# A change to a kernel

A Trainium2 kernel in Tile. Each change is traced through the code before it is run; then its result is given, and at the end why.

## The reference

~~~python
import jax, jax.numpy as jnp
from jax import lax
import numpy as np
D_MODEL = 1024
BATCH = 1
SEQ = 2048
DEPTH = 2
N_A_LAYERS = DEPTH // 2
N_B_LAYERS = DEPTH - N_A_LAYERS
LRU_WIDTH = D_MODEL * 3 // 2
LRU_BLOCKS = 16
LRU_BLOCK_W = LRU_WIDTH // LRU_BLOCKS
CONV_WIDTH = 4
LRU_C = 8.0
N_Q_HEADS = 16
N_KV_HEADS = 2
GROUP = N_Q_HEADS // N_KV_HEADS
HEAD_DIM = 64
ATT_WIDTH = N_Q_HEADS * HEAD_DIM
WINDOW = 128
BLOCK = 128
EPS = 1e-6
kernel_name = "yoco_rglru_swa_sink_alibi_trunk"
def rmsnorm(x, g):
    x32 = x.astype(jnp.float32)
    y = x32 * lax.rsqrt(jnp.mean(x32 * x32, axis=-1, keepdims=True) + EPS)
    return (y * g.astype(jnp.float32)).astype(x.dtype)
def causal_depthwise_conv(u, w, b):
    r = u.shape[-1]
    out = lax.conv_general_dilated(
        u, w.astype(u.dtype)[:, None, :], window_strides=(1,),
        padding=[(CONV_WIDTH - 1, 0)],
        dimension_numbers=("NWC", "WIO", "NWC"),
        feature_group_count=r)
    return out + b.astype(u.dtype)
def _linear_combine(c1, c2):
    a1, b1 = c1
    a2, b2 = c2
    return a1 * a2, a2 * b1 + b2
def rglru_layer(x, norm_g, w_in, conv_w, conv_b, wr, br, wi, bi, lam, w_out):
    bsz, seq, _ = x.shape
    h = rmsnorm(x, norm_g)
    u = h @ w_in
    xb, gate = u[..., :LRU_WIDTH], u[..., LRU_WIDTH:]
    xb = causal_depthwise_conv(xb, conv_w, conv_b)
    xs = xb.reshape(bsz, seq, LRU_BLOCKS, LRU_BLOCK_W)
    r = jax.nn.sigmoid((jnp.einsum('bshi,hij->bshj', xs, wr).reshape(bsz, seq, LRU_WIDTH) + br).astype(jnp.float32))
    i = jax.nn.sigmoid((jnp.einsum('bshi,hij->bshj', xs, wi).reshape(bsz, seq, LRU_WIDTH) + bi).astype(jnp.float32))
    log_a = -LRU_C * r * jax.nn.softplus(-lam.astype(jnp.float32))
    a = jnp.exp(log_a)
    b = jnp.sqrt(-jnp.expm1(2.0 * log_a)) * (i * xb.astype(jnp.float32))
    _, hs = lax.associative_scan(_linear_combine, (a, b), axis=1)
    y = hs.astype(x.dtype) * jax.nn.silu(gate)
    return x + y @ w_out
def sliding_window_sink_attention(q, k, v, sinks):
    bsz, seq = q.shape[0], q.shape[1]
    nb = seq // BLOCK
    qb = q.reshape(bsz, nb, BLOCK, N_KV_HEADS, GROUP, HEAD_DIM)
    def band(t):
        cur = t.reshape(bsz, nb, BLOCK, N_KV_HEADS, HEAD_DIM)
        prev = jnp.concatenate([jnp.zeros_like(cur[:, :1]), cur[:, :-1]], axis=1)
        return jnp.concatenate([prev, cur], axis=2)
    kb, vb = band(k), band(v)
    scale = HEAD_DIM ** -0.5
    s = jnp.einsum('bnqkgd,bnskd->bnkgqs', qb, kb).astype(jnp.float32) * scale
    qi = jnp.arange(BLOCK)[:, None] + BLOCK
    kj = jnp.arange(2 * BLOCK)[None, :]
    dist = qi - kj
    abs_k = jnp.arange(nb)[:, None, None] * BLOCK - BLOCK + kj[None]
    valid = (dist >= 0)[None] & (dist < WINDOW)[None] & (abs_k >= 0)
    slopes = jnp.exp2(-8.0 * jnp.arange(1, N_Q_HEADS + 1, dtype=jnp.float32) / N_Q_HEADS)
    slopes = slopes.reshape(N_KV_HEADS, GROUP)
    alibi = -slopes[:, :, None, None] * dist.astype(jnp.float32)[None, None]
    s = jnp.where(valid[None, :, None, None], s + alibi[None, None], -jnp.inf)
    sink = sinks.astype(jnp.float32).reshape(N_KV_HEADS, GROUP)[None, None, :, :, None, None]
    m = jnp.maximum(jnp.max(s, axis=-1, keepdims=True), sink)
    p = jnp.exp(s - m)
    denom = jnp.sum(p, axis=-1, keepdims=True) + jnp.exp(sink - m)
    p = (p / denom).astype(v.dtype)
    o = jnp.einsum('bnkgqs,bnskd->bnqkgd', p, vb)
    return o.reshape(bsz, seq, ATT_WIDTH)
def swa_layer(x, k, v, norm_g, w_in, q_norm_g, sinks, w_out):
    bsz, seq, _ = x.shape
    h = rmsnorm(x, norm_g)
    u = h @ w_in
    q, gate = u[..., :ATT_WIDTH], u[..., ATT_WIDTH:]
    q = rmsnorm(q.reshape(bsz, seq, N_Q_HEADS, HEAD_DIM), q_norm_g)
    o = sliding_window_sink_attention(q, k, v, sinks)
    y = o * jax.nn.silu(gate)
    return x + y @ w_out
def setup_inputs(seed: int = 0) -> dict:
    key = jax.random.key(seed)
    ks = jax.random.split(key, 20)
    nA, nB, R, D = N_A_LAYERS, N_B_LAYERS, LRU_WIDTH, D_MODEL
    f32 = jnp.float32
    nrm = lambda k, shape, s: jax.random.normal(k, shape, f32) * s
    x = jax.random.normal(ks[0], (BATCH, SEQ, D), f32)
    a_norm_g = 1.0 + nrm(ks[1], (nA, D), 0.02)
    a_w_in = nrm(ks[2], (nA, D, 2 * R), D ** -0.5)
    a_conv_w = nrm(ks[3], (nA, CONV_WIDTH, R), CONV_WIDTH ** -0.5)
    a_conv_b = nrm(ks[4], (nA, R), 0.01)
    a_gate_r_w = nrm(ks[5], (nA, LRU_BLOCKS, LRU_BLOCK_W, LRU_BLOCK_W), LRU_BLOCK_W ** -0.5)
    a_gate_r_b = nrm(ks[6], (nA, R), 0.01)
    a_gate_i_w = nrm(ks[7], (nA, LRU_BLOCKS, LRU_BLOCK_W, LRU_BLOCK_W), LRU_BLOCK_W ** -0.5)
    a_gate_i_b = nrm(ks[8], (nA, R), 0.01)
    a8 = jax.random.uniform(ks[9], (nA, R), f32, 0.9, 0.999)
    a0 = a8 ** (1.0 / LRU_C)
    a_lambda = jnp.log(a0) - jnp.log1p(-a0)
    a_w_out = nrm(ks[10], (nA, R, D), R ** -0.5)
    kv_norm_g = 1.0 + nrm(ks[11], (D,), 0.02)
    w_kv = nrm(ks[12], (D, 2 * N_KV_HEADS * HEAD_DIM), D ** -0.5)
    k_norm_g = 1.0 + nrm(ks[13], (HEAD_DIM,), 0.02)
    b_norm_g = 1.0 + nrm(ks[14], (nB, D), 0.02)
    b_w_in = nrm(ks[15], (nB, D, 2 * ATT_WIDTH), D ** -0.5)
    q_norm_g = 1.0 + nrm(ks[16], (nB, HEAD_DIM), 0.02)
    sinks = nrm(ks[17], (nB, N_Q_HEADS), 0.5)
    b_w_out = nrm(ks[18], (nB, ATT_WIDTH, D), ATT_WIDTH ** -0.5)
    return {"x": x, "a_norm_g": a_norm_g, "a_w_in": a_w_in, "a_conv_w": a_conv_w,
            "a_conv_b": a_conv_b, "a_gate_r_w": a_gate_r_w, "a_gate_r_b": a_gate_r_b,
            "a_gate_i_w": a_gate_i_w, "a_gate_i_b": a_gate_i_b, "a_lambda": a_lambda,
            "a_w_out": a_w_out, "kv_norm_g": kv_norm_g, "w_kv": w_kv, "k_norm_g": k_norm_g,
            "b_norm_g": b_norm_g, "b_w_in": b_w_in, "q_norm_g": q_norm_g, "sinks": sinks,
            "b_w_out": b_w_out}
def reference(x, a_norm_g, a_w_in, a_conv_w, a_conv_b, a_gate_r_w, a_gate_r_b,
              a_gate_i_w, a_gate_i_b, a_lambda, a_w_out, kv_norm_g, w_kv, k_norm_g,
              b_norm_g, b_w_in, q_norm_g, sinks, b_w_out):
    bsz, seq, _ = x.shape
    k = v = None
    for layer in range(DEPTH):
        if layer < N_A_LAYERS:
            l = layer
            x = rglru_layer(x, a_norm_g[l], a_w_in[l], a_conv_w[l], a_conv_b[l],
                            a_gate_r_w[l], a_gate_r_b[l], a_gate_i_w[l], a_gate_i_b[l],
                            a_lambda[l], a_w_out[l])
            if layer == N_A_LAYERS - 1:
                kv = rmsnorm(x, kv_norm_g) @ w_kv
                kv = kv.reshape(bsz, seq, 2, N_KV_HEADS, HEAD_DIM)
                k = rmsnorm(kv[:, :, 0], k_norm_g)
                v = kv[:, :, 1]
        else:
            l = layer - N_A_LAYERS
            x = swa_layer(x, k, v, b_norm_g[l], b_w_in[l], q_norm_g[l], sinks[l], b_w_out[l])
    return x
_drawn_inputs = setup_inputs
def setup_inputs(seed=0):
    import zlib
    import numpy as np
    out = dict(_drawn_inputs(seed))
    spreads = {}
    factors = {'a_norm_g': 5.232,
     'a_gate_r_b': 8.0,
     'a_gate_i_b': 8.0,
     'kv_norm_g': 8.0,
     'k_norm_g': 8.0,
     'b_norm_g': 8.0,
     'q_norm_g': 8.0,
     'sinks': 64.0}
    for name, (base, spread) in spreads.items():
        noise = np.random.default_rng([zlib.crc32(name.encode()), seed]).standard_normal(out[name].shape)
        drawn = base * np.exp(spread * noise) if base else spread * noise
        out[name] = __import__('jax').numpy.asarray(drawn.astype(out[name].dtype))
    for name, factor in factors.items():
        out[name] = (out[name] * factor).astype(out[name].dtype)
    return out
~~~

## The kernel

This version passes the check below. Parts that the changes do not touch are left out, as marked.

~~~python
import itertools
import math
from contextlib import ExitStack
import numpy as np
import concourse.bass as bass
import concourse.tile as tile
from concourse import mybir
from concourse.masks import make_identity
from concourse._compat import with_exitstack
F32 = mybir.dt.float32
F16 = mybir.dt.float16
BF16 = mybir.dt.bfloat16
I32 = mybir.dt.int32
U32 = mybir.dt.uint32
AF = mybir.ActivationFunctionType
ALU = mybir.AluOpType
AX = mybir.AxisListType
P = 128
S = 2048
D = 1024
R = 1536
NB = S // P
KD = D // P
KR = R // P
CH = 512
NCH = S // CH
NTRI = 4
HEADS = 16
HD = 64
EPS = 1e-6
GCOLS = 576
NEG = -3.0e38
GAP_QK, GAP_SOFT, GAP_PT, NORM_AT, SPLIT_AT = 700.0, 8000.0, 9500.0, 0, 5
RATE = (3, 2, 2, 2)
LN2_15 = 15.0 * math.log(2.0)
DEBUG = ()
@with_exitstack
def trunk(ctx, tc, x, wA, gw, par, gains, woA, wkv, wB, woB, vec, alib, out, dbg=None):
    nc = tc.nc
    dbg = dbg or {}
    act, dve, pool, pe = nc.scalar, nc.vector, nc.gpsimd, nc.tensor
    cp = ctx.enter_context(tc.tile_pool(name="cp", bufs=1))
    wp = ctx.enter_context(tc.tile_pool(name="wp", bufs=1))
    xpool = ExitStack()
    xp = xpool.enter_context(tc.tile_pool(name="xn", bufs=1))
    tmp = [xp]
    dr = ctx.enter_context(tc.tile_pool(name="dr", bufs=1, space=bass.MemoryType.DRAM))
    psA = ExitStack()
    tpb = [2]
    psum = [psA.enter_context(tc.tile_pool(name="psA", bufs=1, space=bass.MemoryType.PSUM))]
    id16 = xp.tile([P, P], F16, name="id16")
    make_identity(nc, id16)
    id32 = xp.tile([P, P], F32, name="id32")
    make_identity(nc, id32)
    ones = cp.tile([P, P], F32, name="ones")
    dve.memset(ones, 1.0)
    mhalf = cp.tile([P, HEADS], F32, name="mhalf")
    dve.memset(mhalf, -0.5)
    gain = xp.tile([P, 3 * KD], F32, name="gain")
    nc.sync.dma_start(gain, gains)
    gabs = xp.tile([P, 3 * KD], F32, name="gabs")
    dve.scalar_tensor_tensor(gabs, gain, -1.0, gain, ALU.mult, ALU.max)
    pr = xp.tile([P, KR, 8], F32, name="pr")
    nc.sync.dma_start(pr, par.rearrange("p (t c) -> p t c", c=8))
    yD = dr.tile([NB, P, KR, P], F32, name="yD")
    x1D = dr.tile([NB, P, D], F32, name="x1D")
    def pst(shape, dt, tag, name, bufs):
        return psum[0].tile(shape, dt, tag=tag, name=name, bufs=bufs)
    cnt = [0]
    def uniq(s):
        cnt[0] += 1
        return f"{s}_{cnt[0]}"
    def floor2(mx, n, keep):
        tp = pst([n, P], F32, "tp", uniq("f2t"), 2)
        pe.transpose(tp, mx, id32)
        m1 = xp.tile([n, 1], F32, tag="f2m", name=uniq("f2m"), bufs=2)
        dve.tensor_reduce(m1, tp, AX.X, ALU.max)
        m2 = xp.tile([n, 1], F32, tag="f2n", name=uniq("f2n"), bufs=2)
        dve.tensor_scalar(m2, m1, 1e-30, None, ALU.max)
        m3 = xp.tile([n, 1], F32, tag="f2o", name=uniq("f2o"), bufs=2)
        dve.tensor_scalar(m3.bitcast(U32), m2.bitcast(U32), 0x7F800000, None, ALU.bitwise_and)
        dg = xp.tile([n, n], F32, tag="f2d", name=uniq("f2d"), bufs=2)
        dve.tensor_scalar(dg, id32[:n, :n], m3, None, ALU.mult)
        bp = pst([P, n], F32, "tp", uniq("f2b"), 2)
        pe.matmul(bp, ones[:n, :], dg, start=True, stop=True)
        dve.tensor_copy(keep, bp)
    def col(name, n=1):
        return tmp[0].tile([P, n], F32, tag=f"{name}{n}", name=uniq(name), bufs=2)
    def mm(o, lhsT, rhs, start, stop):
        pe.matmul(o, lhsT, rhs, start=start, stop=stop, skip_group_check=True)
    cb2 = xp.tile([P, 2], F32, name="cb2")
    cneg = xp.tile([P, KR], F32, name="cneg")
    chalf = xp.tile([P, KR], F32, name="chalf")
    def conv_bounds():
        cabs = xp.tile([P, KR, 5], F32, name="cabs")
        dve.scalar_tensor_tensor(cabs, pr[:, :, 0:5], -1.0, pr[:, :, 0:5], ALU.mult, ALU.max)
        csum = xp.tile([P, KR], F32, name="csum")
        dve.tensor_reduce(csum, cabs[:, :, 0:4], AX.X, ALU.add)
        cmx = xp.tile([P, 2], F32, name="cmx")
        dve.tensor_reduce(cmx[:, 0:1], csum, AX.X, ALU.max)
        dve.tensor_reduce(cmx[:, 1:2], cabs[:, :, 4], AX.X, ALU.max)
        floor2(cmx, 2, cb2)
    def decay():
        nlam = xp.tile([P, KR], F32, name="nlam")
        lamv = pr[:, :, 7]
        dve.tensor_scalar(nlam, lamv, -1.0, None, ALU.mult)
        nal = xp.tile([P, KR], F32, name="nal")
        dve.tensor_tensor(nal, nlam, lamv, ALU.min)
        ee = xp.tile([P, KR], F32, name="ee")
        act.activation(ee, nal, AF.Exp)
        e2 = xp.tile([P, KR], F32, name="e2")
        dve.tensor_scalar(e2, ee, 2.0, None, ALU.add)
        e3 = xp.tile([P, KR], F32, name="e3")
        dve.reciprocal(e3, e2)
        sv = xp.tile([P, KR], F32, name="sv")
        dve.tensor_tensor(sv, ee, e3, ALU.mult)
        s2 = xp.tile([P, KR], F32, name="s2")
        dve.tensor_tensor(s2, sv, sv, ALU.mult)
        hn = xp.tile([P, KR], F32, name="hn")
        dve.tensor_scalar(hn, s2, 1.0 / 17.0, 1.0 / 15.0, ALU.mult, ALU.add)
        for d in (13, 11, 9, 7, 5, 3, 1):
            dve.tensor_tensor(hn, hn, s2, ALU.mult)
            dve.tensor_scalar(hn, hn, 1.0 / d, None, ALU.add)
        dve.tensor_tensor(hn, hn, sv, ALU.mult)
        sp = xp.tile([P, KR], F32, name="sp")
        dve.tensor_scalar(sp, nlam, 0.0, None, ALU.max)
        dve.scalar_tensor_tensor(sp, hn, 2.0, sp, ALU.mult, ALU.add)
        dve.tensor_scalar(cneg, sp, -8.0, None, ALU.mult)
        dve.tensor_scalar(chalf, sp, 4.0, None, ALU.mult)
    def wtile(name):
        return wp.tile([P, 2, 3072], F16, tag="W", name=name, bufs=4)
    def absmax_rows(src, nk, gcol, dest):
        a = col("amx", nk)
        dve.tensor_reduce(a, src, AX.X, ALU.max, apply_absolute_value=True)
        dve.tensor_tensor(a, a, gabs[:, gcol : gcol + nk], ALU.mult)
        dve.tensor_reduce(dest, a, AX.X, ALU.max)
    def row_scales(nk, gcol, inv):
        gs = col("gs", nk)
        dve.tensor_scalar(gs, gain[:, gcol : gcol + nk], inv, 16384.0, ALU.mult, ALU.mult)
        return gs
    def split_flat(src, scale, hi, lo):
        act.activation(hi, src, AF.Copy, scale=scale)
        dve.scalar_tensor_tensor(lo, src, scale, hi, ALU.mult, ALU.subtract)
    def rstd10(ss):
        var = col("var")
        dve.tensor_scalar(var, ss, 1.0 / D, EPS, ALU.mult, ALU.add)
        rs = col("rs")
        pool.tensor_tensor(rs, var, mhalf[:, 0:1], ALU.pow)
        r10 = col("r10")
        dve.tensor_scalar(r10, rs, 1024.0, None, ALU.mult)
        return r10
    def normalize(xb, hi, lo):
        ss = col("ss")
        act.activation(lo.bitcast(BF16), xb, AF.Square, accum_out=ss)
        split_flat(xb, rstd10(ss), hi, lo)
    def transpose_to(parts, dest):
        for w in range(2):
            tp = pst([P, KD, P], F16, "tp", uniq("xt"), tpb[0])
            for k in range(KD):
                pe.transpose(tp[:, k], parts[w][:, k * P : (k + 1) * P], id16)
            if w == 0:
                act.copy(dest[:, w], tp)
            else:
                dve.tensor_copy(dest[:, w], tp)
    def flip(src, dest):
        nc.sync.dma_start_transpose(dest, src)
    def run_side(side, n):
        for _ in range(n):
            if next(side, None) is None:
                return
    def drain(g):
        for _ in g or ():
            pass
    PASSES = ((0, 0), (0, 1), (1, 0))
    p1pool = ExitStack()
    p1 = p1pool.enter_context(tc.tile_pool(name="p1", bufs=1, side="right"))
    ymx = xp.tile([P, NCH, KR], F32, name="ymx")
    xnT = [xp.tile([P, 2 * KD * CH], F16, name=f"xnT{c}") for c in range(NCH)]
    xnV = [t.rearrange("p (w k n) -> p w k n", w=2, k=KD) for t in xnT]
    uhist = xp.tile([P, KR, 3], F32, name="uhist")
    hlast = xp.tile([P, KR], F32, name="hlast")
    def stx(name, shape, dt=F32):
        return p1.tile(shape, dt, tag="st", name=uniq(name), bufs=3)
    def load_x(c, b, dst):
        nc.sync.dma_start(dst, x[c * CH + b * P : c * CH + (b + 1) * P, :])
    def turn_x(c, b, parts):
        transpose_to(parts, xnV[c][:, :, :, b * P : (b + 1) * P])
    def xparts(i):
        if i % 2 == 0:
            t = p1.tile([P, 2, D], F16, tag="xhl", name=uniq("xhl"), bufs=1)
            return t[:, 0], t[:, 1]
        return tuple(p1.tile([P, D], F16, tag=f"ri{w}", name=uniq("xri"), bufs=4) for w in range(2))
    def norm_chunk(c):
        for b in range(CH // P):
            xb = stx("xb", [P, D])
            load_x(c, b, xb)
            yield 1
            t = p1.tile([P, 2, D], F16, tag="xhl", name=uniq("xhl"), bufs=1)
            normalize(xb, t[:, 0], t[:, 1])
            flip(t.rearrange("p w d -> p (w d)"), xnV[c].rearrange("p w k n -> p (w k) n")[:, :, b * P : (b + 1) * P])
            yield 1
    def prep_part(g, part, W):
        st = []
        for h in range(2):
            t = stx("st", [P, 4, 384])
            c0 = part * R + g * 384
            nc.sync.dma_start(
                t, wA[:, c0 : c0 + 384].rearrange("(k p) c -> p k c", p=P)[:, 4 * h : 4 * h + 4]
            )
            st.append(t)
        yield 1
        mx = col("mx", 2)
# ... lines 213 to 215 left out
        m = col("m")
        dve.tensor_reduce(m, mx, AX.X, ALU.max)
        pw = col("pw%d" % part)
        floor2(m, 1, pw)
# ... lines 220 to 228 left out
    def prep_gates(g, W):
        st = stx("gst", [P, 2 * GCOLS])
        nc.sync.dma_start(st, gw[g])
        yield 1
        m = col("m")
        dve.tensor_reduce(m, st, AX.X, ALU.max, apply_absolute_value=True)
        yield 1
        pw = col("pwg")
# ... lines 237 to 241 left out
        w = p1.tile([P, 2, 2, GCOLS], F16, tag="gw", name=uniq("gw"), bufs=2)
        for i in range(2):
            split_flat(st[:, i * GCOLS : (i + 1) * GCOLS], sc, w[:, 0, i], w[:, 1, i])
            yield 1
        W["gt"], W["pg"] = w, pw
    def scales_x(g, W):
        px = W["p0"]
        b1 = col("b1")
        dve.tensor_scalar(b1, px, cb2[:, 0:1], 4096.0, ALU.mult, ALU.mult)
        b2 = col("b2")
        dve.scalar_tensor_tensor(b2, cb2[:, 1:2], 2.0, b1, ALU.mult, ALU.add)
        pb = col("pb")
        dve.tensor_scalar(pb.bitcast(U32), b2.bitcast(U32), 0x7F800000, None, ALU.bitwise_and)
# ... lines 255 to 260 left out
        cw = xp.tile([P, 3, 5], F32, tag="cwS", name=uniq("cwS"), bufs=2)
# ... lines 262 to 266 left out
    def scales_g(W):
        rsc = col("rsc")
        dve.tensor_scalar(rsc, W["pb"], W["pg"], 2.0**-28, ALU.mult, ALU.mult)
        gsc = col("gsc2")
        dve.tensor_scalar(gsc, W["p1"], 2.0**-24, None, ALU.mult)
        W["rsc"], W["gsc"] = rsc, gsc
    def prep(g, W):
        yield from prep_part(g, 0, W)
        scales_x(g, W)
        yield from prep_part(g, 1, W)
        yield from prep_gates(g, W)
        scales_g(W)
    def proj(w, j, c, name):
        o = pst([P, CH], F32, "mm", name, 6)
        n = 0
        for wi, xi in PASSES:
            for k in range(KD):
                mm(o, w[:, wi, k, j * P : (j + 1) * P], xnV[c][:, xi, k, :], n == 0, n == 3 * KD - 1)
                n += 1
        return o
    def unit(g, c, W, last=False):
        xs, hls, gss = [], [], []
        def inx(j):
            t = 3 * g + j
            o = proj(W["w0"], j, c, uniq("pu"))
            u = p1.tile([P, CH + 3], F32, tag="u", name=uniq("u"), bufs=3)
            act.copy(u[:, 3:], o)
            if c == 0:
                pool.memset(u[:, 0:3], 0.0)
            else:
                pool.tensor_copy(u[:, 0:3], uhist[:, t])
            if c + 1 < NCH:
                pool.tensor_copy(uhist[:, t], u[:, CH : CH + 3])
            xc = p1.tile([P, CH], F32, tag="xc", name=uniq("xc"), bufs=4)
            cw = W["cw"]
            dve.tensor_scalar(xc, u[:, 0:CH], cw[:, j, 0:1], cw[:, j, 4:5], ALU.mult, ALU.add)
            for d in range(1, 4):
                dve.scalar_tensor_tensor(xc, u[:, d : d + CH], cw[:, j, d : d + 1], xc, ALU.mult, ALU.add)
            hl = p1.tile([P, 2, CH], F16, tag="hl", name=uniq("hl"), bufs=4)
            act.copy(hl[:, 0], xc)
            dve.tensor_tensor(hl[:, 1], xc, hl[:, 0], ALU.subtract)
            xs.append(xc)
            hls.append(hl)
        def ing(j):
            o = proj(W["w1"], j, c, uniq("pg"))
            gs = p1.tile([P, CH], F32, tag="gs", name=uniq("gs"), bufs=4)
            act.activation(gs, o, AF.Sigmoid, scale=W["gsc"])
            dve.scalar_tensor_tensor(gs, o, W["gsc"], gs, ALU.mult, ALU.mult)
            gss.append(gs)
        def gate(w):
            gt = W["gt"]
            o = [pst([P, CH], F32, "mm", uniq("pr"), 6) for _ in range(3)]
            for j in range(3):
                for n, (wi, xi) in enumerate(PASSES):
                    mm(o[j], gt[:, wi, w, j * P : (j + 1) * P], hls[j][:, xi], n == 0, False)
            for n, (wi, xi) in enumerate(PASSES):
                mm(o[0][96:128], gt[:, wi, w, 384:416], hls[1][:, xi], False, n == 2)
                mm(o[1][0:64], gt[:, wi, w, 416:480], hls[0][:, xi], False, n == 2)
            for n, (wi, xi) in enumerate(PASSES):
                mm(o[1][64:128], gt[:, wi, w, 480:544], hls[2][:, xi], False, n == 2)
                mm(o[2][0:32], gt[:, wi, w, 544:576], hls[1][:, xi], False, n == 2)
            row = []
            for j in range(3):
                t = 3 * g + j
                v = p1.tile([P, CH], F32, tag=f"ri{w}", name=uniq("ri"), bufs=4)
                act.activation(v, o[j], AF.Sigmoid, bias=pr[:, t, 5 + w : 6 + w], scale=W["rsc"])
                row.append(v)
            return row
        def decayed(ra):
            qs = []
            for j in range(3):
                t = 3 * g + j
                q = p1.tile([P, CH], F32, tag="q", name=uniq("q"), bufs=3)
                act.activation(q, ra[j], AF.Tanh, scale=chalf[:, t : t + 1])
                qs.append(q)
            for j in range(3):
                t = 3 * g + j
                act.activation(ra[j], ra[j], AF.Exp, scale=cneg[:, t : t + 1])
            for j in range(3):
                act.activation(qs[j], qs[j], AF.Sqrt)
            return qs
        def recur(j, a, i, q):
            t = 3 * g + j
            dve.scalar_tensor_tensor(i, xs[j], W["isig"], i, ALU.mult, ALU.mult)
            dve.scalar_tensor_tensor(q, a, 1.0, q, ALU.add, ALU.mult)
            dve.tensor_tensor(i, i, q, ALU.mult)
            h = p1.tile([P, CH], F32, tag="h", name=uniq("h"), bufs=2)
            init = 0.0 if c == 0 else hlast[:, t : t + 1]
            dve.tensor_tensor_scan(h, a, i, init, ALU.mult, ALU.add)
            if c + 1 < NCH:
                pool.tensor_copy(hlast[:, t : t + 1], h[:, CH - 1 : CH])
            return h
        def emit_y(j, h):
            t = 3 * g + j
            gs = gss[j]
            dve.tensor_tensor(gs, h, gs, ALU.mult)
            dve.tensor_reduce(ymx[:, c, t : t + 1], gs, AX.X, ALU.max, apply_absolute_value=True)
            pool.dma_start(
                yD[4 * c : 4 * c + 4, :, t, :].rearrange("b p n -> p b n"),
                gs.rearrange("p (b n) -> p b n", n=P),
            )
# ... lines 368 to 370 left out
        if not last:
# ... lines 372 to 377 left out
            for j in range(3):
                emit_y(j, recur(j, r[j], i[j], q[j]))
        else:
            ing(0)
            yield 1
# ... lines 383 to 396 left out
    load_x(0, 1, xb0[1])
    next(part0)
    load_x(0, 2, xb0[2])
    load_x(0, 3, xb0[3])
    parts = {}
    for b in range(4):
# ... lines 403 to 406 left out
        if b < 2:
            next(part0)
        if b == 1:
            next(part0)
    turn_x(0, 3, parts[3])
    drain(part0)
    conv_bounds()
    scales_x(0, W0)
    def first_side():
        yield from prep_part(0, 1, W0)
        yield from prep_gates(0, W0)
        decay()
        scales_g(W0)
    def side0():
        for c in range(1, NCH):
            yield from norm_chunk(c)
            yield "chunk"
    def w_out_scale():
        omx = xp.tile([P, KR], F32, name="omx")
        for k in range(KR):
            st = stx("wst", [P, D])
            nc.sync.dma_start(st, woA[k * P : (k + 1) * P, :])
            yield 1
            dve.tensor_reduce(omx[:, k : k + 1], st, AX.X, ALU.max, apply_absolute_value=True)
# ... lines 431 to 434 left out
        iwo = xp.tile([P, 1], F32, name="iwo")
# ... lines 436 to 438 left out
    def w_out_prep(q):
        w = wtile(uniq("wo")).rearrange("p a (k c) -> p a k c", k=3)
        wo.append(w)
        for k in range(3):
            st = stx("wst", [P, D])
            nc.sync.dma_start(st, woA[(3 * q + k) * P : (3 * q + k + 1) * P, :])
            yield 1
            split_flat(st, swo, w[:, 0, k], w[:, 1, k])
    def y_scale(c):
        ym = col("m")
        dve.tensor_reduce(ym, ymx[:, c], AX.X, ALU.max)
        floor2(ym, 1, py[c])
        iy = col("iy")
        dve.reciprocal(iy, py[c])
        dve.tensor_scalar(sy[c], iy, 16384.0, None, ALU.mult)
        dve.tensor_scalar(cA[c], py[c], pwo, 2.0**-28, ALU.mult, ALU.mult)
    pwo = xp.tile([P, 1], F32, name="pwo")
    swo = xp.tile([P, 1], F32, name="swo")
    py, sy, cA = ([xp.tile([P, 1], F32, name=f"{n}{c}") for c in range(NCH)] for n in ("py", "sy", "cA"))
    W = W0
    for g in range(NTRI):
# ... lines 460 to 481 left out
        W = Wn
# ... lines 483 to 486 left out
    bw = ctx.enter_context(tc.tile_pool(name="bw", bufs=1, side="right", reuse_waits="tile"))
    wq = [bw.tile([P, 2, 2, 2 * D], F16, name=f"wq{i}") for i in range(4)]
    wk = bw.tile([P, 2, KD, 256], F16, name="wk")
    vecs = bw.tile([P, 144], F32, name="vecs")
    xT = [bw.tile([P, 2 * KD, P], F16, name=f"xT{i}") for i in range(2)]
    nc.sync.dma_start(vecs, vec)
    pB = {k: bw.tile([P, 1], F32, name=f"pw_{k}") for k in ("kv", "q", "g", "o")}
    swb = bw.tile([P, 1], F32, name="swb")
# ... lines 495 to 501 left out
        h0 = 2 * (KR * P + D)
# ... lines 503 to 523 left out
    def bstage(n):
        stg[0] += 1
        return xnT[3].bitcast(F32)[:, (stg[0] % 2) * 2048 : (stg[0] % 2) * 2048 + n]
# ... lines 527 to 547 left out
    def load_kv(i):
        st = bstage(KD * 256).rearrange("p (k c) -> p k c", k=KD)
        nc.sync.dma_start(st, wkv.rearrange("(k p) c -> p k c", p=P))
        return st, wk[:, 0], wk[:, 1]
    def load_wB(half):
        def f(i):
            st = bstage(2 * D).rearrange("p (k c) -> p k c", k=2)
            nc.sync.dma_start(
                st, wB[2 * i * P : (2 * i + 2) * P, half * D : (half + 1) * D].rearrange("(k p) c -> p k c", p=P)
            )
            v = wq[i][:, :, :, half * D : (half + 1) * D]
            return st, v[:, 0], v[:, 1]
        return f
# ... lines 561 to 584 left out
        for _ in out_block(b):
# ... lines 586 to 595 left out
    psum[0] = ctx.enter_context(tc.tile_pool(name="psB", bufs=1, space=bass.MemoryType.PSUM, reuse_waits="tile"))
    p3 = ctx.enter_context(tc.tile_pool(name="p3", bufs=1, reuse_waits="tile"))
# ... lines 598 to 603 left out
    pU = ppx[:, 4 * D : 6 * D].rearrange("p (w h n) -> p w h n", w=2, h=8)
    def orow(wi, k):
        i = 3 * wi + k % 3 if k < 6 else 2 * wi + k - 6
        return wob[k // 3][:, i * D : (i + 1) * D]
    def prep_out(k):
        stw = p3.tile([P, D], F32, tag="f4", name=uniq("wst"), bufs=2)
        nc.sync.dma_start(stw, woB[k * P : (k + 1) * P, :])
        split_flat(stw, swb, orow(0, k), orow(1, k))
    gg = p3.tile([P, HD], F32, name="gg")
    dve.scalar_tensor_tensor(gg, vecs[:, 0:64], 0.125, vecs[:, 64:128], ALU.mult, ALU.mult)
    ggm = p3.tile([P, 1], F32, name="ggm")
    dve.tensor_reduce(ggm, gg, AX.X, ALU.max, apply_absolute_value=True)
    dve.tensor_scalar(ggm, ggm, 2.0**-20, None, ALU.max)
    pgg = p3.tile([P, 1], F32, name="pgg")
    dve.tensor_scalar(pgg.bitcast(U32), ggm.bitcast(U32), 0x7F800000, None, ALU.bitwise_and)
    igg = p3.tile([P, 1], F32, name="igg")
    dve.reciprocal(igg, pgg)
    gk = p3.tile([P, HD], F32, name="gk")
    dve.tensor_scalar(gk, gg, igg, 2048.0, ALU.mult, ALU.mult)
    qsc = p3.tile([P, HEADS], F32, name="qsc")
    ssc = p3.tile([P, HEADS], F32, name="ssc")
# ... lines 625 to 628 left out
    iss = p3.tile([P, 1], F32, name="iss")
    dve.tensor_scalar(iss, igg, 2.0**15, None, ALU.mult)
    al = p3.tile([P, 2 * P], F32, name="al")
    nc.sync.dma_start(al, alib)
    dve.tensor_scalar(al, al, iss, None, ALU.mult)
    negt = p3.tile([P, P], F32, name="negt")
    pool.affine_select(negt, ones, [[1, P]], ALU.is_gt, 0.0, base=0, channel_multiplier=-1)
    mask = p3.tile([P, P], I32, name="mask")
    dve.tensor_copy(mask, negt)
    dve.tensor_scalar(negt, negt, NEG, None, ALU.mult)
    def eps_of(key, name):
        i = p3.tile([P, 1], F32, name=name + "i")
        dve.reciprocal(i, pB[key])
        e = p3.tile([P, 1], F32, name=name)
        dve.tensor_scalar(i, i, 2.0**24, None, ALU.mult)
        dve.tensor_tensor(e, i, i, ALU.mult)
        dve.tensor_scalar(e, e, EPS, None, ALU.mult)
        return e
    epsk = eps_of("kv", "epsk")
    epsq = eps_of("q", "epsq")
    gscB = p3.tile([P, 1], F32, name="gscB")
    dve.tensor_scalar(gscB, pB["g"], 2.0**-24, None, ALU.mult)
    cB = p3.tile([P, 1], F32, name="cB")
    dve.tensor_scalar(cB, pB["o"], pB["kv"], 2.0**-31, ALU.mult, ALU.mult)
    st = [dict() for _ in range(NB)]
    def proj3(o, xt, w, n0, n1):
        i = 0
        for xi, wi in PASSES:
            for k in range(KD):
                mm(o, xt[:, xi * KD + k, :], w(wi, k)[:, n0:n1], i == 0, i == 3 * KD - 1)
                i += 1
                if i % 4 == 0:
                    yield 4 * (n1 - n0) / 2.4
    def qrow(wi, k):
        return wq[k // 2][:, wi, k % 2, :]
    def kvrow(wi, k):
        return wk[:, wi, k, :]
    def fetch(b):
        xb = p3.tile([P, D], F32, tag="x1", name=uniq("x1"), bufs=4)
        nc.sync.dma_start(xb, x1D[b])
        st[b]["x1"] = xb
    def norm(b):
        normalize(st[b]["x1"], xhl[:, 0:D], xhl[:, D : 2 * D])
        flip(xhl, xT[b % 2])
    def project(b):
        d = st[b]
        xt = xT[b % 2]
        kv = pst([P, 256], F32, "mm", uniq("pkv"), 3)
        yield from proj3(kv, xt, kvrow, 0, 256)
        kn = p3.tile([P, 2, HD], F32, tag="kn", name=uniq("kn"), bufs=1)
        kss = col("kss", 2)
        for h in range(2):
            act.activation(kn[:, h], kv[:, h * 64 : h * 64 + 64], AF.Square, accum_out=kss[:, h : h + 1])
        kva = col("kva", 2)
        dve.tensor_scalar(kva, kss, 1.0 / HD, epsk, ALU.mult, ALU.add)
        rk = col("rk", 2)
        pool.tensor_tensor(rk, kva, mhalf[:, 0:2], ALU.pow)
        kd = p3.tile([P, 2, 2, 2, HD], F16, tag="kd", name=uniq("kd"), bufs=1)
        for h in range(2):
            dve.scalar_tensor_tensor(kn[:, h], kv[:, h * 64 : h * 64 + 64], rk[:, h : h + 1], gk, ALU.mult, ALU.mult)
        for r in range(2):
            act.copy(kd[:, :, 0, r], kn)
        for r in range(2):
            pool.tensor_tensor(kd[:, :, 1, r], kn, kd[:, :, 0, 0], ALU.subtract)
        kt = p3.tile([P, 2, 2, 2, P], F16, tag="kT", name=uniq("kT"), bufs=2)
        flip(
            kd.rearrange("p h w r d -> p (h w r d)"), kt.rearrange("p h w r n -> p (h w) r n")[:, :, 1, :]
        )
        if b == 0:
            pool.memset(kt[:, :, :, 0, :], 0.0)
        else:
            pool.tensor_copy(kt[:, :, :, 0, :], st[b - 1]["kT"][:, :, :, 1, :])
        d["kT"] = kt
        v32 = p3.tile([P, 2, HD], F32, tag="v32", name=uniq("v32"), bufs=2)
        act.activation(v32, kv[:, 128:256].rearrange("p (h d) -> p h d", h=2), AF.Copy, scale=2.0**-21)
        vt = p3.tile([P, 2, 2, 2, HD], F16, tag="vt", name=uniq("vt"), bufs=2)
        act.copy(vt[:, 0, :, 0], v32)
        pool.tensor_tensor(vt[:, 0, :, 1], v32, vt[:, 0, :, 0], ALU.subtract)
        vd = p3.tile([P, 2, HD], F32, tag="vd", name=uniq("vd"), bufs=1)
        if b == 0:
            pool.tensor_scalar(vd, v32, -1.0, None, ALU.mult)
        else:
            pool.tensor_tensor(vd, st[b - 1]["v32"], v32, ALU.subtract)
        act.copy(vt[:, 1, :, 0], vd)
        pool.tensor_tensor(vt[:, 1, :, 1], vd, vt[:, 1, :, 0], ALU.subtract)
        d["v32"], d["vt"] = v32, vt
        qn = p3.tile([P, HEADS, HD], F32, tag="f4", name=uniq("qn"), bufs=2)
        qh = p3.tile([P, HEADS, 2, HD], F16, tag="qh", name=uniq("qh"), bufs=1)
        sq = qh.rearrange("p h r d -> p (h r d)").bitcast(F32)
        qss = col("qss", HEADS)
        for n in range(2):
            o = pst([P, CH], F32, "mm", uniq("pq"), 3)
            yield from proj3(o, xt, qrow, n * CH, n * CH + CH)
            sl = qn[:, 8 * n : 8 * n + 8].rearrange("p h d -> p (h d)")
            act.activation(sq[:, n * CH : n * CH + CH], o, AF.Square)
            act.copy(sl, o)
        dve.tensor_reduce(qss, sq.rearrange("p (h d) -> p h d", d=HD), AX.X, ALU.add)
        qva = col("qva", HEADS)
        dve.tensor_scalar(qva, qss, 1.0 / HD, epsq, ALU.mult, ALU.add)
        rq = col("rq", HEADS)
        pool.tensor_tensor(rq, qva, mhalf, ALU.pow)
        rq2 = col("rq2", HEADS)
        pool.tensor_tensor(rq2, rq, qsc, ALU.mult)
        pool.tensor_tensor(qn, qn, rq2.unsqueeze(2).to_broadcast([P, HEADS, HD]), ALU.mult)
        d["qn"], d["qh"] = qn, qh
    def split_q(b):
        d = st[b]
        qn, qh = d["qn"], d["qh"]
        act.copy(qh[:, :, 0], qn)
        dve.tensor_tensor(qh[:, :, 1], qn, qh[:, :, 0], ALU.subtract)
        qT = p3.tile([P, HEADS, P], F16, tag="qT", name=uniq("qT"), bufs=1)
        flip(qh.rearrange("p h r d -> p (h r d)"), qT)
        d["qT"] = qT
    def project_gate(b):
        d = st[b]
        xt = xT[b % 2]
        gs = p3.tile([P, D], F32, tag="gs", name=uniq("gs"), bufs=2)
        for n in range(2):
            o = pst([P, CH], F32, "mm", uniq("pg"), 3)
            yield from proj3(o, xt, qrow, D + n * CH, D + n * CH + CH)
            sl = gs[:, n * CH : n * CH + CH]
            act.activation(sl, o, AF.Sigmoid, scale=gscB)
            dve.scalar_tensor_tensor(sl, o, gscB, sl, ALU.mult, ALU.mult)
        d["gs"] = gs
    def attend(b):
        d = st[b]
        qT, kt, vt = d["qT"], d["kT"], d["vt"]
        s = p3.tile([P, HEADS, P], F32, tag="s", name=uniq("s"), bufs=1)
        rl = col("rl", HEADS)
        lsum = col("lsum", HEADS)
        mr = col("mr", HEADS)
        mt = col("mt", HEADS)
        bi = col("bi", HEADS)
        sk = col("sk", HEADS)
        def soft(n):
            hs = slice(8 * n, 8 * n + 8)
            dve.tensor_tensor(mt[:, hs], mr[:, hs], ssc[:, hs], ALU.mult)
            dve.tensor_tensor(mt[:, hs], mt[:, hs], vecs[:, 128 + 8 * n : 136 + 8 * n], ALU.max)
            dve.tensor_scalar(bi[:, hs], mt[:, hs], -1.0, LN2_15, ALU.mult, ALU.add)
            for h in range(8 * n, 8 * n + 8):
                dve.tensor_scalar(s[:, h], s[:, h], ssc[:, h : h + 1], bi[:, h : h + 1], ALU.mult, ALU.add)
            act.activation(s[:, hs], s[:, hs], AF.Exp)
            dve.tensor_tensor(sk[:, hs], vecs[:, 128 + 8 * n : 136 + 8 * n], bi[:, hs], ALU.add)
            act.activation(sk[:, hs], sk[:, hs], AF.Exp)
        def norms(n):
            hs = slice(8 * n, 8 * n + 8)
            dve.tensor_reduce(lsum[:, hs], s[:, hs], AX.X, ALU.add)
            dve.tensor_tensor(lsum[:, hs], lsum[:, hs], sk[:, hs], ALU.add)
            dve.reciprocal(rl[:, hs], lsum[:, hs])
        def scale_gate(n):
            hs = slice(8 * n, 8 * n + 8)
            gv = d["gs"].rearrange("p (h d) -> p h d", d=HD)
            pool.tensor_tensor(gv[:, hs], gv[:, hs], rl[:, hs].unsqueeze(2).to_broadcast([P, 8, HD]), ALU.mult)
        def cut(n):
            hs = slice(8 * n, 8 * n + 8)
            ph = p3.tile([P, 2, 8, P], F16, tag="ph", name=uniq("ph"), bufs=2)
            dve.tensor_copy(ph[:, 0], s[:, hs])
            dve.tensor_tensor(ph[:, 1], s[:, hs], ph[:, 0], ALU.subtract)
            return ph
        def turn(n, ph):
            flip(ph.rearrange("p w h n -> p (w h n)"), pT.rearrange("p w h n -> p (w h) n"))
            for w in range(2):
                pool.affine_select(
                    pU[:, w], pT[:, w], [[0, 8], [-1, P]], ALU.is_gt, 0.0, base=0, channel_multiplier=1
                )
        def weigh(n, y):
            for q4 in range(2):
                o = pst([P, 4, 2, HD], F32, "po", uniq("po"), 2)
                for i in range(4):
                    h = 4 * q4 + i
                    of = o[:, i].rearrange("p a d -> p (a d)")
                    mm(of, pT[:, 0, h], vt[:, 0, n].rearrange("p a d -> p (a d)"), True, False)
                    mm(of, pU[:, 0, h], vt[:, 1, n].rearrange("p a d -> p (a d)"), False, False)
                    mm(o[:, i, 0], pT[:, 1, h], vt[:, 0, n, 0], False, False)
                    mm(o[:, i, 0], pU[:, 1, h], vt[:, 1, n, 0], False, True)
                c0 = n * CH + q4 * 256
                yv = y[:, c0 : c0 + 256].rearrange("p (h d) -> p h d", d=HD)
                act.copy(yv, o[:, :, 1])
                dve.tensor_tensor(yv, yv, o[:, :, 0], ALU.add)
                if q4 == 0:
                    yield 800
        for hp in range(8):
            o = pst([P, 2, 2 * P], F32, "s", uniq("s"), 3)
            for i in range(2):
                h = 2 * hp + i
                for w in range(2):
                    mm(o[:, i], qT[:, h], kt[:, h // 8, w].rearrange("p r n -> p (r n)"), w == 0, w == 1)
            sl = s[:, 2 * hp : 2 * hp + 2]
            act.copy(sl, o[:, :, P:])
            dve.copy_predicated(sl, mask.unsqueeze(1).to_broadcast([P, 2, P]), o[:, :, 0:P])
            if b == 0:
                dve.tensor_tensor(sl, sl, negt.unsqueeze(1).to_broadcast([P, 2, P]), ALU.add)
            for i in range(2):
                h = 2 * hp + i
                dve.tensor_tensor_reduce(
                    s[:, h], s[:, h], al[:, i * P : (i + 1) * P], 1.0, -3.4e38, ALU.add, ALU.max, mr[:, h : h + 1]
                )
            yield GAP_QK
            if hp == 3:
                soft(0)
                turn(0, cut(0))
                norms(0)
        soft(1)
        c1 = cut(1)
        norms(1)
        yield GAP_SOFT
        scale_gate(0)
        y = p3.tile([P, D], F32, tag="f4", name=uniq("y"), bufs=2)
        yield from weigh(0, y)
        turn(1, c1)
        scale_gate(1)
        yield GAP_PT
        yield from weigh(1, y)
        dve.tensor_tensor(y, y, d["gs"], ALU.mult)
        ya = col("ya")
        dve.tensor_reduce(ya, y, AX.X, ALU.max, apply_absolute_value=True)
        dve.tensor_scalar(ya, ya, 1e-30, None, ALU.max)
        pyb = col("pyb")
        dve.tensor_scalar(pyb.bitcast(U32), ya.bitcast(U32), 0x7F800000, None, ALU.bitwise_and)
# ... lines 848 to 855 left out
        yT = p3.tile([P, 2 * KD, P], F16, tag="yT", name=uniq("yT"), bufs=1)
        flip(yhl, yT)
        d["yT"] = yT
    def finish(b):
        d = st[b]
        yT = d["yT"]
        for n in range(2):
            o = pst([P, CH], F32, "mm", uniq("pf"), 3)
            yield from proj3(o, yT, orow, n * CH, n * CH + CH)
            sl = d["x1"][:, n * CH : n * CH + CH]
            dve.scalar_tensor_tensor(sl, o, d["co"], sl, ALU.mult, ALU.add)
        pool.dma_start(out[b * P : (b + 1) * P, :], d["x1"])
    def between(b):
# ... lines 869 to 872 left out
        if b > 0:
            if b == NB - 1:
                yield from project_gate(b)
            for i, t in enumerate(finish(b - 1)):
                if i == SPLIT_AT and b + 1 < NB:
                    split_q(b + 1)
                yield t
        if b + 2 < NB:
            for i, t in enumerate(project_gate(b + 1)):
                if i == NORM_AT:
                    norm(b + 2)
                if b == 0 and i == SPLIT_AT:
                    split_q(1)
                yield t
                if b == 0 and i < KD:
                    prep_out(i)
    def weave(main, fill):
        debt = 0.0
        for gap in main:
            debt += gap
            while fill is not None and debt > 0:
                t = next(fill, None)
                if t is None:
                    fill = None
                else:
                    debt -= t
        drain(fill)
# ... lines 900 to 903 left out
    drain(project(0))
    for i, t in enumerate(project_gate(0)):
        if i == SPLIT_AT:
            split_q(0)
    drain(project(1))
# ... lines 909 to 911 left out
_OUTS = [((S, D), "float32")]
def _layout(inputs):
    f = lambda n: np.ascontiguousarray(np.asarray(inputs[n]), dtype=np.float32)
    wr, wi = f("a_gate_r_w")[0], f("a_gate_i_w")[0]
    gw = np.zeros((NTRI, P, 2, GCOLS), np.float32)
    for g in range(NTRI):
        for i, w in enumerate((wr, wi)):
            b = w[4 * g : 4 * g + 4]
            o = gw[g, :, i]
            o[0:96, 0:96] = b[0]
            o[96:128, 96:128] = b[1][0:32, 0:32]
            o[0:64, 128:192] = b[1][32:96, 32:96]
            o[64:128, 192:256] = b[2][0:64, 0:64]
            o[0:32, 256:288] = b[2][64:96, 64:96]
            o[32:128, 288:384] = b[3]
            o[0:64, 384:416] = b[1][32:96, 0:32]
            o[96:128, 416:480] = b[1][0:32, 32:96]
            o[0:32, 480:544] = b[2][64:96, 0:64]
            o[64:128, 544:576] = b[2][0:64, 64:96]
    par = np.zeros((P, KR, 8), np.float32)
    par[:, :, 0:4] = f("a_conv_w")[0].reshape(4, KR, P).transpose(2, 1, 0)
    for c, n in ((4, "a_conv_b"), (5, "a_gate_r_b"), (6, "a_gate_i_b"), (7, "a_lambda")):
        par[:, :, c] = f(n)[0].reshape(KR, P).T
    gains = np.concatenate(
        [g.reshape(KD, P).T for g in (f("a_norm_g")[0], f("kv_norm_g"), f("b_norm_g")[0])], axis=1
    )
    vec = np.broadcast_to(
        np.concatenate([f("q_norm_g")[0], f("k_norm_g"), f("sinks")[0]])[None, :], (P, 144)
    )
    slopes = np.exp2(-8.0 * np.arange(1, HEADS + 1, dtype=np.float32) / HEADS).astype(np.float32)
    q, j = np.arange(P)[:, None], np.arange(P)[None, :]
    dist = np.where(j <= q, q - j, q - j + P).astype(np.float32)
    alib = -slopes[None, :2, None] * dist[:, None, :]
    return {
        "x": f("x")[0],
        "wA": f("a_w_in")[0],
        "gw": gw.reshape(NTRI, P, 2 * GCOLS),
        "par": par.reshape(P, KR * 8),
        "gains": gains,
        "woA": f("a_w_out")[0],
        "wkv": f("w_kv"),
        "wB": f("b_w_in")[0],
        "woB": f("b_w_out")[0],
        "vec": vec,
        "alib": alib.reshape(P, 2 * P).astype(np.float32),
    }
def kernel(**inputs):
    import concourse.bacc as _bacc
    from concourse.bass_utils import run_bass_kernel_spmd as _run
    nc = _bacc.Bacc("TRN2", target_bir_lowering=False, num_devices=1)
    arrays, args = {}, []
    for name, a in _layout(inputs).items():
        a = np.ascontiguousarray(a)
        arrays[f"in_{name}_dram"] = a
        args.append(
            nc.dram_tensor(f"in_{name}_dram", a.shape, mybir.dt.from_np(a.dtype), kind="ExternalInput").ap()
        )
    for i, (shape, dtype) in enumerate(_OUTS):
        dt = mybir.dt.from_np(np.dtype(dtype))
        args.append(nc.dram_tensor(f"out_{i}_dram", shape, dt, kind="ExternalOutput").ap())
    with tile.TileContext(nc) as tc:
        trunk(tc, *args)
    r = _run(nc, [arrays], core_ids=[0])
    return r.results[0]["out_0_dram"].reshape(1, S, D)
~~~

## The check

Each version is built for the chip and then run in the instruction-level simulator with its race detector on. The run must end, and the outputs must be finite and agree with the reference within bounds. A version can fail by a data race, a semaphore race, a deadlock, NaN or inf, wrong values, a read of memory that it has not written, or a refusal by the build. The simulator fills memory that was never written with NaN and refuses most reads of bytes that still belong to an earlier tile. Tile gives a tile its slot at its first write; tiles of one tag take their slots in the order in which the code first writes them, while other ready work may be reordered; a deadlock over slots is found when the kernel is built.

## Change 1, to the kernel above

~~~diff
--- before.py
+++ after.py
@@ -28,9 +28,9 @@
 HEADS = 16
 HD = 64
 EPS = 1e-6
-GCOLS = 576
+GCOLS = 480
 NEG = -3.0e38
-GAP_QK, GAP_SOFT, GAP_PT, NORM_AT, SPLIT_AT = 700.0, 8000.0, 9500.0, 0, 5
+GAP_QK, GAP_SOFT, GAP_PT, NORM_AT, SPLIT_AT = 1400.0, 8000.0, 9500.0, 0, 5
 RATE = (3, 2, 2, 2)
 LN2_15 = 15.0 * math.log(2.0)
 DEBUG = ()
@@ -286,6 +286,7 @@
         return o
     def unit(g, c, W, last=False):
         xs, hls, gss = [], [], []
+        b3 = p1.tile([P, 2, CH], F16, tag="b3", name=uniq("b3"), bufs=2)
         def inx(j):
             t = 3 * g + j
             o = proj(W["w0"], j, c, uniq("pu"))
@@ -305,6 +306,8 @@
             hl = p1.tile([P, 2, CH], F16, tag="hl", name=uniq("hl"), bufs=4)
             act.copy(hl[:, 0], xc)
             dve.tensor_tensor(hl[:, 1], xc, hl[:, 0], ALU.subtract)
+            r = slice(32 * j, 32 * j + 32)
+            nc.sync.dma_start(b3[r], hl[r])
             xs.append(xc)
             hls.append(hl)
         def ing(j):
@@ -320,11 +323,9 @@
                 for n, (wi, xi) in enumerate(PASSES):
                     mm(o[j], gt[:, wi, w, j * P : (j + 1) * P], hls[j][:, xi], n == 0, False)
             for n, (wi, xi) in enumerate(PASSES):
-                mm(o[0][96:128], gt[:, wi, w, 384:416], hls[1][:, xi], False, n == 2)
-                mm(o[1][0:64], gt[:, wi, w, 416:480], hls[0][:, xi], False, n == 2)
-            for n, (wi, xi) in enumerate(PASSES):
-                mm(o[1][64:128], gt[:, wi, w, 480:544], hls[2][:, xi], False, n == 2)
-                mm(o[2][0:32], gt[:, wi, w, 544:576], hls[1][:, xi], False, n == 2)
+                for j in range(3):
+                    r = slice(32 * j, 32 * j + 32)
+                    mm(o[j][r], gt[0:96, wi, w, 384 + 32 * j : 416 + 32 * j], b3[0:96, xi], False, n == 2)
             row = []
             for j in range(3):
                 t = 3 * g + j
@@ -734,8 +735,10 @@
     def split_q(b):
         d = st[b]
         qn, qh = d["qn"], d["qh"]
-        act.copy(qh[:, :, 0], qn)
-        dve.tensor_tensor(qh[:, :, 1], qn, qh[:, :, 0], ALU.subtract)
+        qv = qh.rearrange("p (a b) r d -> p a (b r) d", b=2)
+        q2 = qn.rearrange("p (a b) d -> p a b d", b=2)
+        act.copy(qv[:, :, 0:4:3], q2)
+        dve.tensor_tensor(qv[:, :, 1:3], q2, qv[:, :, 0:4:3], ALU.subtract)
         qT = p3.tile([P, HEADS, P], F16, tag="qT", name=uniq("qT"), bufs=1)
         flip(qh.rearrange("p h r d -> p (h r d)"), qT)
         d["qT"] = qT
@@ -807,24 +810,29 @@
                 dve.tensor_tensor(yv, yv, o[:, :, 0], ALU.add)
                 if q4 == 0:
                     yield 800
-        for hp in range(8):
-            o = pst([P, 2, 2 * P], F32, "s", uniq("s"), 3)
+        for h0 in range(0, HEADS, 4):
+            o = [pst([P, 2, 2 * P], F32, "s", uniq("s"), 3) for _ in range(2)]
+            for a in range(2):
+                for i in range(2):
+                    kh = kt[:, h0 // 8, 0].rearrange("p r n -> p (r n)")
+                    mm(o[a][:, i], qT[:, h0 + 2 * i + a], kh, True, False)
             for i in range(2):
-                h = 2 * hp + i
-                for w in range(2):
-                    mm(o[:, i], qT[:, h], kt[:, h // 8, w].rearrange("p r n -> p (r n)"), w == 0, w == 1)
-            sl = s[:, 2 * hp : 2 * hp + 2]
-            act.copy(sl, o[:, :, P:])
-            dve.copy_predicated(sl, mask.unsqueeze(1).to_broadcast([P, 2, P]), o[:, :, 0:P])
-            if b == 0:
-                dve.tensor_tensor(sl, sl, negt.unsqueeze(1).to_broadcast([P, 2, P]), ALU.add)
-            for i in range(2):
-                h = 2 * hp + i
-                dve.tensor_tensor_reduce(
-                    s[:, h], s[:, h], al[:, i * P : (i + 1) * P], 1.0, -3.4e38, ALU.add, ALU.max, mr[:, h : h + 1]
-                )
+                for a in range(2):
+                    r = slice(0, 128)
+                    kl = kt[r, h0 // 8, 1].rearrange("p r n -> p (r n)")
+                    mm(o[a][:, i], qT[r, h0 + 2 * i + a], kl, False, True)
+            for a in range(2):
+                sl = s[:, h0 + a : h0 + 4 : 2]
+                act.copy(sl, o[a][:, :, P:])
+                dve.copy_predicated(sl, mask.unsqueeze(1).to_broadcast([P, 2, P]), o[a][:, :, 0:P])
+                if b == 0:
+                    dve.tensor_tensor(sl, sl, negt.unsqueeze(1).to_broadcast([P, 2, P]), ALU.add)
+                for h in (h0 + a, h0 + a + 2):
+                    dve.tensor_tensor_reduce(
+                        s[:, h], s[:, h], al[:, a * P : (a + 1) * P], 1.0, -3.4e38, ALU.add, ALU.max, mr[:, h : h + 1]
+                    )
             yield GAP_QK
-            if hp == 3:
+            if h0 == 4:
                 soft(0)
                 turn(0, cut(0))
                 norms(0)
@@ -918,20 +926,21 @@
         for i, w in enumerate((wr, wi)):
             b = w[4 * g : 4 * g + 4]
             o = gw[g, :, i]
-            o[0:96, 0:96] = b[0]
-            o[96:128, 96:128] = b[1][0:32, 0:32]
-            o[0:64, 128:192] = b[1][32:96, 32:96]
-            o[64:128, 192:256] = b[2][0:64, 0:64]
-            o[0:32, 256:288] = b[2][64:96, 64:96]
-            o[32:128, 288:384] = b[3]
-            o[0:64, 384:416] = b[1][32:96, 0:32]
-            o[96:128, 416:480] = b[1][0:32, 32:96]
-            o[0:32, 480:544] = b[2][64:96, 0:64]
-            o[64:128, 544:576] = b[2][0:64, 64:96]
+            for j in range(3):
+                m = [r for r in range(P) if r // 32 != j]
+                o[np.ix_(m, [j * P + r for r in m])] = b[j]
+            o[0:96, 384:480] = b[3]
+    perm = []
+    for g in range(NTRI):
+        for j in range(3):
+            m = iter(range(96 * (4 * g + j), 96 * (4 * g + j + 1)))
+            for r in range(P):
+                perm.append(96 * (4 * g + 3) + r if r // 32 == j else next(m))
+    perm = np.array(perm)
     par = np.zeros((P, KR, 8), np.float32)
-    par[:, :, 0:4] = f("a_conv_w")[0].reshape(4, KR, P).transpose(2, 1, 0)
+    par[:, :, 0:4] = f("a_conv_w")[0][:, perm].reshape(4, KR, P).transpose(2, 1, 0)
     for c, n in ((4, "a_conv_b"), (5, "a_gate_r_b"), (6, "a_gate_i_b"), (7, "a_lambda")):
-        par[:, :, c] = f(n)[0].reshape(KR, P).T
+        par[:, :, c] = f(n)[0].reshape(R)[perm].reshape(KR, P).T
     gains = np.concatenate(
         [g.reshape(KD, P).T for g in (f("a_norm_g")[0], f("kv_norm_g"), f("b_norm_g")[0])], axis=1
     )
@@ -944,11 +953,11 @@
     alib = -slopes[None, :2, None] * dist[:, None, :]
     return {
         "x": f("x")[0],
-        "wA": f("a_w_in")[0],
+        "wA": f("a_w_in")[0][:, np.concatenate([perm, R + perm])],
         "gw": gw.reshape(NTRI, P, 2 * GCOLS),
         "par": par.reshape(P, KR * 8),
         "gains": gains,
-        "woA": f("a_w_out")[0],
+        "woA": f("a_w_out")[0][perm],
         "wkv": f("w_kv"),
         "wB": f("b_w_in")[0],
         "woB": f("b_w_out")[0],
~~~

### Trace

1. The diff, in order.
   - `GCOLS` 576→480: changes `gw`, the `gst` staging and the `gw` tag. `GAP_QK` 700→1400 changes weave pacing only.
   - `unit`: new tile `b3` [P,2,512] F16, tag `b3`, 2 bufs, in `p1`.
   - `inx`: DMA of `hl[r]` into `b3[r]`, r = 32j..32j+31, on sync.
   - `gate`: four kinds of correction matmul become one per j, K=96, M=32, into `o[j][r]`.
   - `split_q`: `qh` written through a pair view, hi at 0 and 3, lo at 1 and 2.
   - `attend`: heads in fours, two PSUM tiles of tag `s` per trip, matmuls reordered, strided `s` slices, `soft(0)` at `h0 == 4`.
   - `_layout`: new block packing, and `perm` applied to conv, biases, lambda, `wA`, `woA`.

2. Is `perm` consistent with the packing? For g=0, j=1, positions 0..31 and 64..127 take channels 96..191 in turn, and positions 32..63 take 288+32..288+63. The weights put `b[1]` on rows and columns m = {0..31, 64..127}, in the same order. For j=0 the exceptions are 288..319, for j=2 352..383. Thus `b3[0:96]` holds block 3's channels 0..95 in order, against `o[0:96, 384:480] = b[3]`. Columns 384+32j..416+32j give outputs 32j..32j+31, landing in `o[j][32j:32j+32]`, exactly where block 3 sits. For g=3, j=2 the last index is 96*15+95 = 1535, in range. The projection columns (both halves), conv weights, four per-channel vectors and rows of `woA` all take the same `perm`. The permutation cancels.

3. Do the gate accumulations keep their written-bits? `o[j]` is [P,512] F32, a full bank. The main pass for j starts at n=0 over 128 partitions, and only `False` starts follow in that bank. The main weights have zeros in columns of block 3, so the corrections supply the missing sum. K=96 starts at partition 0 for both operands, and the output starts at 0, 32 or 64 with M=32, all legal column tiles.

4. Who writes `b3` before its read? All three DMAs come from `inx(0..2)`, each filling 32 partitions; the read covers 0:96 only. Partitions 96..127 are never read. The unprinted lines of `unit` contain the order of `inx` and `gate`, but `gate` already needs all three entries of `hls`, so the three DMAs precede it in the code. Tile tracks them as writers of `b3` and readers of `hl`. Two bufs follow the units, and the DMA depends only on earlier work. No cycle shows.

5. Space. In bytes per partition:
   - `p1`: st 18432, xhl 4096, ri 16384, gw 7680, u 6240, xc 8192, hl 8192, gs 8192, q 6144, h 4096, b3 4096, total 91744.
   - `wp`: 49152. `xnT`: 65536. `cp`: 576.
   - Small `xp` tiles, partly unprinted: about 5.3 KB.

   The sum is about 212350 against about 208 KiB. The growth is 4096 − 1536 = 2560. The total is tight and cannot be closed exactly, since tiles are in omitted lines; no printed line shows an overflow.

6. Is `split_q` right? The view `p (a b) r d -> p a (b r) d` has steps 256, 64, 1. Index `0:4:3` picks 0 and 3: the even head's r=0 and the odd head's r=1. Index `1:3` is the even head's r=1 and the odd head's r=0. The subtraction pairs b=0 with index 0 and b=1 with index 3, so each lo belongs to its head. After the flip an odd head has lo in partitions 0..63 and hi in 64..127. `kd` duplicates k over r, so contracting all 128 partitions gives the same sum. The square sums in `sq` were reduced earlier, an overlap Tile sees.

7. Head indices in `attend`. At h0=0, a=0: `qT` heads 0 and 2, slice `0:4:2`. At a=1: heads 1 and 3, slice `1:4:2`. At h0=12, a=1: heads 13 and 15. The alibi column is parity a, formerly i = h mod 2; equal. Trip h0=4 ends with heads 0..7 ready for `soft(0)`, as `hp == 3` did. `h0 // 8` picks the correct kv head. Two `s` tiles per trip within three bufs are evacuated in the same trip, so no slot deadlock; banks are 3+2+3 = 8.

8. Which bank bits does the new matmul order leave? `o[a]` is [P,2,256] F32 = 2048 bytes, one bank, with i=0 in columns 0..255 and i=1 in 256..511. The old order ran, for each i, `w == 0` as start and `w == 1` right after, so group i=0 was complete before i=1 started. The new order first runs
   `mm(o[a][:, i], qT[:, h0 + 2 * i + a], kh, True, False)` for i=0 and i=1, then
   `mm(o[a][:, i], qT[r, h0 + 2 * i + a], kl, False, True)`.

9. Trace of bank `o[0]`, h0=0. Head 0 hi-k, start: bits cleared over the bank, columns 0..255 written, bits set. Head 2 hi-k, start: bits cleared over the whole bank again, columns 256..511 written and set; columns 0..255 keep data but have clear bits. Head 0 lo-k, no start: bits clear, so it overwrites rather than adds. Head 2 lo-k: bits set, adds correctly. The Trainium skill's PSUM page states exactly this: a starting matmul clears a zero region of the whole 2 KiB bank in the written quadrants, and a second open group's start makes the first group's next matmul overwrite, with no error. `skip_group_check=True` removes the group check's complaint.

10. Could anything restore the bits? The loop over a goes to the other bank, and no intervening matmul writes columns 0..255 of `o[0]`. The same happens in `o[1]` to head 1, and in every later trip to heads h0 and h0+1. At h0=12, heads 12 and 13 suffer. Half the heads, 0,1,4,5,8,9,12,13, are left with only q times the fp16 remainder of k, roughly a two-thousandth of the true score.

11. Is the effect visible? With q and k gains scaled by 8, true scores are large, so losing them turns peaked softmax weights into ones set almost wholly by alibi and sink. The values stay finite: max, exp and the reciprocal see ordinary numbers. Eight heads of y then carry wrong outputs into `out`.

12. Weighing. The permutation, the `b3` staging and `split_q` close. Space is tight but shows no printed overflow and would come first if it failed. The certain fault on every schedule is the second start in an open bank in `attend`. The expected result is finite wrong values.

Verdict before the run: it gives wrong values (chance of passing: 5 in 100).

### Result

The version gave wrong values.

~~~text
output 0 (1, 2048, 1024): relative error 6.294e-01 (under 2e-2 is asked for); farthest at (0, 985, 315): 40.73826217651367 for -121.11408996582031
~~~

## Trying a fix

Steps 8 to 10 of the trace found this fault: the second start in each `o[a]` bank drops the first head's hi-k product. The message's relative error 6.294e-01 against 2e-2, with finite 40.738 for -121.114 at (0, 985, 315), fits eight of sixteen heads scored wrongly.

~~~diff
--- before.py
+++ after.py
@@ -816,5 +816,5 @@
                 for i in range(2):
                     kh = kt[:, h0 // 8, 0].rearrange("p r n -> p (r n)")
-                    mm(o[a][:, i], qT[:, h0 + 2 * i + a], kh, True, False)
+                    mm(o[a][:, i], qT[:, h0 + 2 * i + a], kh, i == 0, False)
             for i in range(2):
                 for a in range(2):
~~~

With `i == 0` only the first hi-k matmul of each bank starts. It clears the bank's bits, so the `i == 1` matmul overwrites its own columns and sets their bits; both lo-k matmuls then add. The interleaving stays, and no tile, slot or byte count changes. The cure leans on TensorE issuing the two hi-k matmuls in code order. A smaller risk is a permutation error in unprinted lines that the wrong scores hid. Chance of passing: 92 in 100.

The patched version passed the check.

The run confirms that, with the start flag kept only for `i == 0`, the outputs agree with the reference; the patched version was not run on a chip. The patch cures the fault. The interleaving of the two heads, the permutation, the `b3` staging and the new `qh` layout all stay, so nothing of the change is given up. The starts in `weigh` need no mending, since each head's group there ends before the next begins.

## Why change 1 failed

The rule comes from the Trainium skill's PSUM page: a matmul with the start flag clears the written-bits, not the data, over the whole 2 KiB bank in the quadrants that it writes, and a later matmul without the flag overwrites wherever the bit is clear.

In the original loop the `w == 0` and `w == 1` matmuls of one head were adjacent, so each group was complete before the next start. By the measured bank rule a chip would also compute wrong scores, without an error.

The trace in hindsight. The verdict before the run was right. Step 9 decided it, with step 10 listing the heads that lose the high part. Recounted: the bank is 2 × 256 × 4 = 2048 bytes, eight heads are hit, `p1` sums to 91744, and the growth is 4096 − 1536 = 2560. Step 5 left space open because small `xp` tiles are unprinted; the failing version ran to an output, so it fits. Step 4 rested partly on unprinted lines of `unit`. The permutation, `b3` and `split_q` stay in the patched version, which passed, and that supports steps 2, 3, 4 and 6.

To carry over. When matmuls are reordered so that two accumulation groups in one PSUM bank and quadrant are open together, check that only the first matmul issued there carries the start flag and that the groups use disjoint columns. On trn2, zeroing the region first and starting none of the matmuls also works.
